# Order of the steps that build the Strassen-Winograd sum planes in Planes.sums

A Trainium2 kernel in Tile, reviewed for correctness before it was run.

## The reference

~~~python
import jax
import jax.numpy as jnp
from jax import lax
import numpy as np
D_MODEL = 1024
BATCH = 1
SEQ = 1024
DEPTH = 1
GRID_W = 64
CTX_LEN = 256
N_HEADS_NA = 8
HEAD_DIM_NA = 64
WIN_H = 8
WIN_W = 16
NA_QCOLS = 16
NA_KCOLS = 32
N_HEADS_MLA = 8
MLA_Q_RANK = 768
MLA_KV_RANK = 256
MLA_NOPE_DIM = 64
MLA_ROPE_DIM = 32
MLA_V_DIM = 64
D_FF = 2816
ROPE_BASE = 10000.0
RMS_EPS = 1e-6
ATTN_QBLOCK = 128
N_MOD = 9
HALF_STEP = 0.5
NA_WIDTH = N_HEADS_NA * HEAD_DIM_NA
MLA_QK_DIM = MLA_NOPE_DIM + MLA_ROPE_DIM
IN_SPLITS = (NA_WIDTH, 2 * NA_WIDTH, 3 * NA_WIDTH, 3 * NA_WIDTH + MLA_Q_RANK,
             3 * NA_WIDTH + MLA_Q_RANK + MLA_KV_RANK,
             3 * NA_WIDTH + MLA_Q_RANK + MLA_KV_RANK + MLA_ROPE_DIM)
IN_COLS = IN_SPLITS[-1] + 2 * D_MODEL
kernel_name = 'hybrid_natten_mla_macaron_block'
def _rmsnorm(x, g):
    x32 = x.astype(jnp.float32)
    y = x32 * lax.rsqrt(jnp.mean(x32 * x32, axis=-1, keepdims=True) + RMS_EPS)
    return y.astype(x.dtype) * g
def _modnorm(x, g_pre, shift, scale):
    return _rmsnorm(x, g_pre) * (1 + scale) + shift
def _residual(x, y, g_post, gate, weight):
    return x + weight * gate * _rmsnorm(y, g_post)
def _swiglu(h, w1, w3, w2):
    return (jax.nn.silu(h @ w1) * (h @ w3)) @ w2
def _axial_angles(n_tokens):
    half = MLA_ROPE_DIM // 4
    freqs = ROPE_BASE ** (-jnp.arange(half, dtype=jnp.float32) / half)
    t = jnp.arange(n_tokens)
    rows = (t // GRID_W).astype(jnp.float32)
    cols = (t % GRID_W).astype(jnp.float32)
    return rows[:, None] * freqs, cols[:, None] * freqs
def _rope_axis(x, ang):
    half = x.shape[-1] // 2
    cos = jnp.cos(ang)[None, :, None, :].astype(x.dtype)
    sin = jnp.sin(ang)[None, :, None, :].astype(x.dtype)
    x1, x2 = x[..., :half], x[..., half:]
    return jnp.concatenate([x1 * cos - x2 * sin, x2 * cos + x1 * sin], axis=-1)
def _axial_rope(x, ang_r, ang_c):
    a = MLA_ROPE_DIM // 2
    return jnp.concatenate([_rope_axis(x[..., :a], ang_r), _rope_axis(x[..., a:], ang_c)], axis=-1)
def _project(h, w_in, b_gate, g_q, g_kv, w_uq, w_ukv):
    B, T, _ = h.shape
    qa, ka, va, cq, ckv, kr, gates = jnp.split(h @ w_in, IN_SPLITS, axis=-1)
    heads = lambda t, n: t.reshape(B, T, n, -1)
    q = heads(_rmsnorm(cq, g_q) @ w_uq, N_HEADS_MLA)
    kv = heads(_rmsnorm(ckv, g_kv) @ w_ukv, N_HEADS_MLA)
    g = jax.nn.sigmoid(gates + b_gate)
    return (heads(qa, N_HEADS_NA), heads(ka, N_HEADS_NA), heads(va, N_HEADS_NA),
            q[..., :MLA_NOPE_DIM], q[..., MLA_NOPE_DIM:],
            kv[..., :MLA_NOPE_DIM], kr[:, :, None, :], kv[..., MLA_NOPE_DIM:],
            g[..., :D_MODEL], g[..., D_MODEL:])
def _mla_q(q_nope, q_rope):
    return jnp.concatenate([q_nope, q_rope], axis=-1)
def _mla_k(k_nope, k_rope):
    k_rope = jnp.broadcast_to(k_rope, k_nope.shape[:-1] + (k_rope.shape[-1],))
    return jnp.concatenate([k_nope, k_rope], axis=-1)
def _attend(q, k, v):
    s = jnp.einsum('bqhd,bkhd->bhqk', q * q.shape[-1] ** -0.5, k).astype(jnp.float32)
    p = jax.nn.softmax(s, axis=-1).astype(v.dtype)
    return jnp.einsum('bhqk,bkhd->bqhd', p, v)
def _blocked_attention(q, k, v):
    B, S, H, dq = q.shape
    qb = q.reshape(B, S // ATTN_QBLOCK, ATTN_QBLOCK, H, dq).swapaxes(0, 1)
    out = lax.map(lambda qq: _attend(qq, k, v), qb)
    return out.swapaxes(0, 1).reshape(B, S, H, v.shape[-1])
def _na_column_tables():
    n_blk = GRID_W // NA_QCOLS
    j = np.arange(n_blk)
    k_start = np.clip(j * NA_QCOLS - WIN_W // 2, 0, GRID_W - NA_KCOLS)
    key_col = k_start[:, None] + np.arange(NA_KCOLS)
    q_col = j[:, None] * NA_QCOLS + np.arange(NA_QCOLS)
    w_start = np.clip(q_col - WIN_W // 2, 0, GRID_W - WIN_W)
    kc = key_col[:, None, :]
    valid = (kc >= w_start[..., None]) & (kc < w_start[..., None] + WIN_W)
    off = np.clip(kc - q_col[..., None], -(WIN_W - 1), WIN_W - 1) + (WIN_W - 1)
    return jnp.asarray(key_col, jnp.int32), jnp.asarray(valid), jnp.asarray(off, jnp.int32)
def _neighbourhood_attention(q, k, v, k_ctx, v_ctx, rpb, n_rows):
    B, S, H, d = q.shape
    kh = min(WIN_H, n_rows)
    n_blk = GRID_W // NA_QCOLS
    n_loc = kh * NA_KCOLS
    key_col, valid, col_off = _na_column_tables()
    grid = lambda t: t.reshape(B, n_rows, GRID_W, H, t.shape[-1])
    qg, kg, vg = grid(q * d ** -0.5), grid(k), grid(v)
    neg = jnp.finfo(jnp.float32).min
    def row(r):
        rs = jnp.clip(r - kh // 2, 0, n_rows - kh)
        q_r = lax.dynamic_index_in_dim(qg, r, axis=1, keepdims=False).reshape(B, n_blk, NA_QCOLS, H, d)
        k_b = jnp.moveaxis(lax.dynamic_slice_in_dim(kg, rs, kh, axis=1)[:, :, key_col], 2, 1)
        v_b = jnp.moveaxis(lax.dynamic_slice_in_dim(vg, rs, kh, axis=1)[:, :, key_col], 2, 1)
        row_off = rs + jnp.arange(kh) - r + (WIN_H - 1)
        bias = rpb[:, row_off[None, None, :, None], col_off[:, :, None, :]]
        s_loc = jnp.einsum('bjqhd,bjakhd->bhjqak', q_r, k_b).astype(jnp.float32) + bias.astype(jnp.float32)
        s_loc = jnp.where(valid[:, :, None, :], s_loc, neg).reshape(B, H, n_blk, NA_QCOLS, n_loc)
        s_ctx = jnp.einsum('bjqhd,bkhd->bhjqk', q_r, k_ctx).astype(jnp.float32)
        p = jax.nn.softmax(jnp.concatenate([s_loc, s_ctx], axis=-1), axis=-1).astype(v.dtype)
        p_loc = p[..., :n_loc].reshape(B, H, n_blk, NA_QCOLS, kh, NA_KCOLS)
        o = (jnp.einsum('bhjqak,bjakhd->bjqhd', p_loc, v_b)
             + jnp.einsum('bhjqk,bkhd->bjqhd', p[..., n_loc:], v_ctx))
        return o.reshape(B, GRID_W, H, v.shape[-1])
    out = lax.map(row, jnp.arange(n_rows))
    return jnp.moveaxis(out, 0, 1).reshape(B, S, H, v.shape[-1])
def _merge(o_na, o_mla, g_na, g_mla, w_o_na, w_o_mla, w_out):
    B, T = o_na.shape[:2]
    y = g_na * (o_na.reshape(B, T, -1) @ w_o_na) + g_mla * (o_mla.reshape(B, T, -1) @ w_o_mla)
    return y @ w_out
def setup_inputs(seed: int = 0) -> dict:
    key = jax.random.key(seed)
    ks = jax.random.split(key, 24)
    nrm = lambda k, shape, s: jax.random.normal(k, shape, jnp.float32) * s
    D = D_MODEL
    return {
        'x': nrm(ks[0], (BATCH, SEQ, D), 1.0),
        'c': nrm(ks[1], (BATCH, D), 1.0),
        'ctx': nrm(ks[2], (BATCH, CTX_LEN, D), 1.0),
        'c_ctx': nrm(ks[3], (D,), 1.0),
        'w_ada': nrm(ks[4], (DEPTH, D, N_MOD * D), 0.5 * D ** -0.5),
        'b_ada': nrm(ks[5], (DEPTH, N_MOD * D), 0.02),
        'norm_g': 1.0 + nrm(ks[6], (DEPTH, 6, D), 0.02),
        'ffn1_w1': nrm(ks[7], (DEPTH, D, D_FF), D ** -0.5),
        'ffn1_w3': nrm(ks[8], (DEPTH, D, D_FF), D ** -0.5),
        'ffn1_w2': nrm(ks[9], (DEPTH, D_FF, D), D_FF ** -0.5),
        'w_in': nrm(ks[10], (DEPTH, D, IN_COLS), D ** -0.5),
        'b_gate': nrm(ks[11], (DEPTH, 2 * D), 0.1),
        'g_q_lora': 1.0 + nrm(ks[12], (DEPTH, MLA_Q_RANK), 0.02),
        'g_kv_lora': 1.0 + nrm(ks[13], (DEPTH, MLA_KV_RANK), 0.02),
        'w_uq': nrm(ks[14], (DEPTH, MLA_Q_RANK, N_HEADS_MLA * MLA_QK_DIM), MLA_Q_RANK ** -0.5),
        'w_ukv': nrm(ks[15], (DEPTH, MLA_KV_RANK, N_HEADS_MLA * (MLA_NOPE_DIM + MLA_V_DIM)), MLA_KV_RANK ** -0.5),
        'rpb': nrm(ks[16], (DEPTH, N_HEADS_NA, 2 * WIN_H - 1, 2 * WIN_W - 1), 0.1),
        'w_o_na': nrm(ks[17], (DEPTH, NA_WIDTH, D), NA_WIDTH ** -0.5),
        'w_o_mla': nrm(ks[18], (DEPTH, N_HEADS_MLA * MLA_V_DIM, D), (N_HEADS_MLA * MLA_V_DIM) ** -0.5),
        'w_out': nrm(ks[19], (DEPTH, D, D), D ** -0.5),
        'ffn2_w1': nrm(ks[20], (DEPTH, D, D_FF), D ** -0.5),
        'ffn2_w3': nrm(ks[21], (DEPTH, D, D_FF), D ** -0.5),
        'ffn2_w2': nrm(ks[22], (DEPTH, D_FF, D), D_FF ** -0.5),
    }
def reference(x, c, ctx, c_ctx, w_ada, b_ada, norm_g, ffn1_w1, ffn1_w3, ffn1_w2, w_in, b_gate,
              g_q_lora, g_kv_lora, w_uq, w_ukv, rpb, w_o_na, w_o_mla, w_out, ffn2_w1, ffn2_w3, ffn2_w2):
    n_lat = x.shape[1]
    n_rows = n_lat // GRID_W
    ang_r, ang_c = _axial_angles(n_lat)
    h_ctx = ctx
    for l in range(DEPTH):
        last = l == DEPTH - 1
        m = jnp.split((jax.nn.silu(c) @ w_ada[l] + b_ada[l])[:, None, :], N_MOD, axis=-1)
        mc = jnp.split(jax.nn.silu(c_ctx) @ w_ada[l] + b_ada[l], N_MOD, axis=-1)
        g = norm_g[l]
        x = _residual(x, _swiglu(_modnorm(x, g[0], m[0], m[1]), ffn1_w1[l], ffn1_w3[l], ffn1_w2[l]),
                      g[1], m[2], HALF_STEP)
        h_ctx = _residual(h_ctx, _swiglu(_modnorm(h_ctx, g[0], mc[0], mc[1]), ffn1_w1[l], ffn1_w3[l], ffn1_w2[l]),
                          g[1], mc[2], HALF_STEP)
        pw = (w_in[l], b_gate[l], g_q_lora[l], g_kv_lora[l], w_uq[l], w_ukv[l])
        qa, ka, va, qn, qr, kn, kr, vb, ga, gb = _project(_modnorm(x, g[2], m[3], m[4]), *pw)
        cqa, cka, cva, cqn, cqr, ckn, ckr, cvb, cga, cgb = _project(_modnorm(h_ctx, g[2], mc[3], mc[4]), *pw)
        o_na = _neighbourhood_attention(qa, ka, va, cka, cva, rpb[l], n_rows)
        k_ctx_mla = _mla_k(ckn, ckr)
        q_mla = _mla_q(qn, _axial_rope(qr, ang_r, ang_c))
        k_mla = jnp.concatenate([k_ctx_mla, _mla_k(kn, _axial_rope(kr, ang_r, ang_c))], axis=1)
        v_mla = jnp.concatenate([cvb, vb], axis=1)
        o_mla = _blocked_attention(q_mla, k_mla, v_mla)
        y = _merge(o_na, o_mla, ga, gb, w_o_na[l], w_o_mla[l], w_out[l])
        x = _residual(x, y, g[3], m[5], 1.0)
        if not last:
            yc = _merge(_attend(cqa, cka, cva), _attend(_mla_q(cqn, cqr), k_ctx_mla, cvb),
                        cga, cgb, w_o_na[l], w_o_mla[l], w_out[l])
            h_ctx = _residual(h_ctx, yc, g[3], mc[5], 1.0)
            h_ctx = _residual(h_ctx, _swiglu(_modnorm(h_ctx, g[4], mc[6], mc[7]), ffn2_w1[l], ffn2_w3[l], ffn2_w2[l]),
                              g[5], mc[8], HALF_STEP)
        x = _residual(x, _swiglu(_modnorm(x, g[4], m[6], m[7]), ffn2_w1[l], ffn2_w3[l], ffn2_w2[l]),
                      g[5], m[8], HALF_STEP)
    return x
_drawn_inputs = setup_inputs
def setup_inputs(seed=0):
    import zlib
    import numpy as np
    out = dict(_drawn_inputs(seed))
    spreads = {}
    factors = {'norm_g': 5.431, 'b_gate': 5.141, 'g_q_lora': 8.0, 'g_kv_lora': 8.0, 'rpb': 8.0}
    for name, (base, spread) in spreads.items():
        noise = np.random.default_rng([zlib.crc32(name.encode()), seed]).standard_normal(out[name].shape)
        drawn = base * np.exp(spread * noise) if base else spread * noise
        out[name] = jnp.asarray(drawn.astype(out[name].dtype))
    for name, factor in factors.items():
        out[name] = (out[name] * factor).astype(out[name].dtype)
    return out
~~~

## The kernel before

This version passed the check below.

Parts that the change does not touch are left out, as marked.

~~~python
from contextlib import ExitStack
from itertools import chain
import concourse.bass as bass
import concourse.tile as tile
from concourse import mybir
from concourse._compat import with_exitstack
F32 = mybir.dt.float32
F32R = mybir.dt.float32r
BF16 = mybir.dt.bfloat16
AF = mybir.ActivationFunctionType
ALU = mybir.AluOpType
AX = mybir.AxisListType
P = 128
D = 1024
DFF = 2816
NF = DFF // P
NLAT = 1024
NCTX = 256
KD = D // P
NH = 8
QR = 768
QK = 96
EPS = 1e-6
MS = QK ** -0.5
GN = 14
TBUFS = 20
LEAD1, LEAD2, PLEAD = 18, 14, 12
NP = NF // 2
NEG = -3.0e38
FMIN = -3.4028235e38
KSTART = (0, 8, 24, 32)
BVAR = (0, 1, 1, 2)
CHUNKS = ((0, 512), (512, 512), (1024, 256))
# ... lines 34 to 36 left out
def hybrid_block(ctx: ExitStack, tc: tile.TileContext, a: dict, out: bass.AP):
    nc = tc.nc
    PSUM = bass.MemoryType.PSUM
    DRAM = bass.MemoryType.DRAM
    cp = ctx.enter_context(tc.tile_pool(name="consts", bufs=1))
    sp = ctx.enter_context(tc.tile_pool(name="stats", bufs=12))
    ps = ctx.enter_context(tc.tile_pool(name="ps", bufs=1, space=PSUM))
    dp = ctx.enter_context(tc.tile_pool(name="scratch", bufs=1, space=DRAM))
# ... lines 45 to 49 left out
    def open_pool(key, name, bufs, side):
        pools[key] = tc.alloc_tile_pool(name=nm(name), bufs=bufs, side=side, reuse_waits="tile")
# ... lines 52 to 54 left out
    def U(dt=F32, key="u"):
        return pools[key].tile([P, 1024], dt, tag="u", name=nm("x" + key))
    def V(dt=F32):
        return U(dt, "v")
    def W(dt=F32R, key="w", n=1024):
        return pools[key].tile([P, n], dt, tag=key, name=nm(key))
    def T2(dt=F32, n=512):
        return pools["t"].tile([P, n], dt, tag="t", name=nm("t"))
    def ST(n=1):
        return sp.tile([P, n], F32, tag=f"st{n}", name=nm("st"))
    def DR(shape):
        n = nm("d")
        return dp.tile(shape, F32, tag=n, name=n)
    PBUFS = {"s": 3, "m": 3, "v": 2}
    def PB(tag):
        return ps.tile([P, 512], F32, tag=tag, name=nm("b" + tag), bufs=PBUFS[tag])
# ... lines 71 to 75 left out
    def const(name, shape, src=None, dt=F32):
        t = cp.tile(shape, dt, tag=name, name=name)
# ... lines 78 to 126 left out
    class Plan:
        def __init__(self):
            self.main, self.side = [], {}
        def step(self, *fs):
            self.main += fs
            return len(self.main)
        def spread(self, steps, first, last):
            for x, f in enumerate(steps):
                self.side.setdefault(first + x * (last - first) // len(steps), []).append(f)
        def run(self):
            for i, f in enumerate(self.main):
# ... lines 138 to 152 left out
    def split_to(hi, lo, src):
        act.copy(hi, src)
        vec.tensor_tensor(lo, src, f32(hi), op=ALU.subtract)
        return hi, lo
    def split(src, n=512, key="u"):
# ... lines 158 to 188 left out
    pool.memset(sc, 0.0)
    mod = [const(f"mod{m}", [P, 2, KD]) for m in range(9)]
    class Ada:
        def __init__(self, m):
            self.m = m
            self.bank = PB("v")
        def load(self, k):
            r = V()
            ld(r, a["wada"][k * P:(k + 1) * P, self.m * D:(self.m + 1) * D])
            return r
        def step(self, k, r):
            for g in range(4):
                mmul(self.bank[32 * g:32 * g + 32, :256], sc[:, k, :], r[:, g * 256:(g + 1) * 256],
                     start=(k == 0), stop=(k == KD - 1))
        def end(self):
            self.rows = T2()
            vec.tensor_copy(self.rows[:, :256], self.bank[:, :256])
            self.turn()
        def turn(self):
            rows = self.rows
            pt = PB("v").rearrange("p (t g c) -> p t g c", t=4, c=32)
            for t in range(2):
                turn_(pt[:, t, :, :], rows[:, t * P:(t + 1) * P], ident)
            b = bada[:, self.m, :].rearrange("p (g t) -> p g t", t=2)
            for v in range(2):
                vec.tensor_tensor(mod[self.m][:, v, :].rearrange("p (g t) -> p g t", t=2),
                                  pt[:, 0:2, :, v].rearrange("p t g -> p g t"), b, op=ALU.add)
    class AdaHalf:
        def __init__(self, m):
            self.m = m
        def load(self, r, k, h):
            ld(r[:, h * 512:(h + 1) * 512],
               a["wada"][k * P:(k + 1) * P, self.m * D + h * 512:self.m * D + (h + 1) * 512])
        def step(self, k, h, r):
            if k == 0:
                self.bank = PB("v")
            for g in range(4):
                mmul(self.bank[32 * g:32 * g + 32, :P], sc[:, k, :], r[:, h * 512 + g * P:h * 512 + (g + 1) * P],
                     start=(k == 0), stop=(k == KD - 1))
        def end(self):
            self.rows = T2()
            vec.tensor_copy(self.rows[:, :P], self.bank[:, :P])
        def turn(self, h, col, g):
            pt = PB("v")
            turn_(pt[:, :P], self.rows[:, :P], ident)
            pv = pt[:, :P].rearrange("p (g c) -> p g c", c=32)
            def one(v):
                x, y = [t[:, v, 4 * h:4 * h + 4] for t in (mod[self.m], col)]
                vec.tensor_tensor(x, pv[:, :, v], bada[:, self.m, 4 * h:4 * h + 4], op=ALU.add)
                vec.scalar_tensor_tensor(y, x, 1.0, ng[:, g, 4 * h:4 * h + 4], op0=ALU.add, op1=ALU.mult)
            one(0)
            return lambda: one(1)
    class AdaSum(Ada):
        def __init__(self, m, wide=False):
            self.m = m
            self.acc = []
            for _ in range(2 if m < 5 else 1):
                t = V() if wide else None
                self.acc.append([t[:, h * 512:(h + 1) * 512] if wide else T2() for h in range(2)])
        def load(self, k, h):
            self.r = getattr(self, "r", {})
            r = self.r[k, h] = T2()
            ld(r, a["wada"][k * P:(k + 1) * P, self.m * D + h * 512:self.m * D + (h + 1) * 512])
        def step(self, k, h):
            r = self.r.pop((k, h))
            for v, t in enumerate(self.acc):
                if k == 0:
                    vec.tensor_scalar(t[h], r, sc[:, k, v:v + 1], None, op0=ALU.mult)
                else:
                    vec.scalar_tensor_tensor(t[h], r, sc[:, k, v:v + 1], t[h], op0=ALU.mult, op1=ALU.add)
        def end(self, v, h, tag):
            pb, s = PB(tag), ST(4)
            for k in range(4):
                turn_(pb[:, k * P:(k + 1) * P], self.acc[v][h][:, k * P:(k + 1) * P], ident)
            vec.tensor_reduce(s, pb.rearrange("p (k c) -> p k c", k=4), axis=AX.X, op=ALU.add)
            vec.tensor_tensor(mod[self.m][:, v, 4 * h:4 * h + 4], s, bada[:, self.m, 4 * h:4 * h + 4], op=ALU.add)
    cols = {}
    def ada_steps(ms, wide=False, tag="v"):
        s = []
        cur = {}
        def step(m, k, h):
            if m not in cur:
                cur[m] = AdaSum(m, wide)
            if k:
                cur[m].step(k - 1, h)
            if k < KD:
                cur[m].load(k, h)
        def end(m, v, h, last):
            cur[m].end(v, h, tag)
            if last and m == 4:
                cols["a1"] = scale_col("a1", 4, 2, 2)
            if last and m == 7:
                cols["a2"] = scale_col("a2", 7, 4, 1)
        for m in ms:
            s += [lambda m=m, k=k, h=h: step(m, k, h) for k in range(KD + 1) for h in range(2)]
            ends = [(v, h) for v in range(2 if m < 5 else 1) for h in range(2)]
            s += [lambda: None] * 2 + [lambda m=m, e=e: end(m, *e, e == ends[-1]) for e in ends]
        return s
    def scale_col(name, m, g, nv):
        t = const(name, [P, 2, KD])
        for v in range(nv):
            vec.scalar_tensor_tensor(t[:, v, :], mod[m][:, v, :], 1.0, ng[:, g, :], op0=ALU.add, op1=ALU.mult)
        return t
    def gate_col(m, g, v, weight):
        col = ST(8)
        vec.scalar_tensor_tensor(col, mod[m][:, v, :], float(weight), ng[:, g, :], op0=ALU.mult, op1=ALU.mult)
        return col
    def gate_rows(col, key="u", tag="s"):
        row = U(key=key)
        for h in range(2):
            pb = PB(tag)
            for k in range(4):
                turn_(pb[:, k * P:(k + 1) * P], col[:, 4 * h + k:4 * h + k + 1].to_broadcast([P, P]), ident)
            act.copy(row[:, h * 512:(h + 1) * 512], pb)
        return row
    def rstd(src, n):
        junk = T2(BF16, 1024)
        ss = ST()
        act.activation(junk[:, :n], src, AF.Square, accum_out=ss)
        r = ST()
        pool.tensor_scalar(ss, ss, 1.0 / n, EPS, op0=ALU.mult, op1=ALU.add)
        pool.tensor_tensor(r, ss, mhalf[:, 0:1], op=ALU.pow)
        return r
    def high_low(hi, lo, t, pb, bias, scale, own):
        act.activation(t, pb, AF.Identity, bias=bias, scale=scale)
        if own:
            act.activation(hi, pb, AF.Identity, bias=bias, scale=scale)
        else:
            vec.tensor_copy(hi, t)
        vec.tensor_tensor(lo, t, f32(hi), op=ALU.subtract)
    def turned_tiles(xs, k):
        pb = PA()
        for i, x in enumerate(xs):
            turn_(pb[:, i * P:(i + 1) * P], x[:, k * P:(k + 1) * P], ident)
        return pb
    def half(us, k):
        return us[k // 2][:, (k % 2) * 512:(k % 2) * 512 + 512]
    class Planes:
        def __init__(self, keys):
            self.f, self.us, self.keys = {}, {}, keys
        def make(self, name):
            key = self.keys[name]
            us = [[U(F32R, key) for _ in range(2)] for _ in range(2)]
            self.us[name] = us
            self.f[name] = [[half(us[hl], k) for hl in range(2)] for k in range(4)]
        def fill0(self, xs, acol, scol, v):
            self.t1 = []
            def step(k):
                if k % 4 == 0:
                    self.make("a11" if k < 4 else "a12")
                if k % 2 == 0:
                    self.t1.append(U(key=self.keys["t1"]))
                pb = turned_tiles(xs, k)
                t = half(self.t1, k)
                high_low(*self.f["a11" if k < 4 else "a12"][k % 4], t, pb, scol[:, v, k:k + 1], acol[:, v, k:k + 1], k % 2)
            return [lambda k=k: step(k) for k in range(KD)]
        def fill1(self, xs, acol, scol, v):
            self.t2 = []
            def step(k):
                if k % 2 == 0:
                    self.t2.append(U(key=self.keys["t2"]))
                if k == 4:
                    self.make("a22")
                pb = turned_tiles(xs, k)
                t = half(self.t2, k)
                b, c = scol[:, v, k:k + 1], acol[:, v, k:k + 1]
                if k >= 4:
                    high_low(*self.f["a22"][k - 4], t, pb, b, c, k % 2)
                else:
                    act.activation(t, pb, AF.Identity, bias=b, scale=c)
            return [lambda k=k: step(k) for k in range(KD)]
        def sums(self):
            def parts(name, src):
                us = self.us[name] = [[], []]
                def one(x):
                    for hl in range(2):
                        us[hl].append(U(F32R, "u" if (name, x, hl) == self.keys.get("u") else self.keys[name]))
                    split_to(us[0][x], us[1][x], src()[x])
                    if x:
                        self.f[name] = [[half(us[hl], k) for hl in range(2)] for k in range(4)]
                return [lambda x=x: one(x) for x in range(2)]
            t11, t12, t21, t22 = [lambda o=o, s=s: getattr(self, s)[o:o + 2] for s, o in
                                  (("t1", 0), ("t1", 2), ("t2", 0), ("t2", 2))]
            def op(eng, out, x, y, o):
                return [lambda i=i: eng.tensor_tensor(out()[i], x()[i], y()[i], op=o) for i in range(2)]
            return (op(vec, t22, t22, t21, ALU.add) + op(vec, t21, t11, t21, ALU.subtract)
                    + op(vec, t11, t22, t11, ALU.subtract) + parts("s2", t11) + parts("s1", t22)
                    + op(vec, t12, t12, t11, ALU.subtract) + parts("s3", t21) + parts("s4", t12))
    class Unit:
        def __init__(self, h, srcs, emit):
            self.h, self.srcs, self.emit = h, srcs, emit
            self.w, self.r = {}, {}
            self.led, self.fix = False, None
        def load(self, x, key="u"):
            if x < 2 and callable(self.srcs[x]):
                self.r[x] = U(key=key)
                self.srcs[x](self.r[x])
            elif x < 2:
                self.r[x] = load(self.srcs[x], key=key)
            elif self.led:
                self.m1 = T2()
                ld(self.m1, self.md)
        def load_half(self, o):
            if o == 0:
                self.r[0] = U()
            ld(self.r[0][:, o * 512:(o + 1) * 512], self.srcs[0][:, o * 512:(o + 1) * 512])
        def split(self, name, key="u"):
            b = {"11": (0, 0), "21": (0, 1), "12": (1, 0), "22": (1, 1)}
            if name in b:
                x, o = b[name]
                src = self.r[x][:, o * 512:(o + 1) * 512]
            else:
                src = self.t[int(name[1]) - 1]
            self.w[name] = split(src, key=key)
        def sum(self, i):
            if i == 1:
                self.t = []
            q = {f"{r}{c}": self.r[c - 1][:, (r - 1) * 512:r * 512] for r in (1, 2) for c in (1, 2)}
            x, y = {1: ("12", "11"), 2: ("22", 0), 3: ("22", "12"), 4: ("21", 1)}[i]
            t = T2()
            vec.tensor_tensor(t, q[x], q[y] if isinstance(y, str) else self.t[y], op=ALU.subtract)
            self.t.append(t)
        def all_steps(self):
            names = (() if self.led else ("11", "21")) + ("t2", "t1", "t3", "22", "t4")
            return [lambda n=n: self.split(n) for n in names]
        def before(self):
            first = {} if self.led else {"p7": lambda: self.split("11"), "p4": lambda: self.split("21")}
            return [("p5", lambda: self.sum(1)), ("p7", lambda: self.sum(2)), ("p7", lambda: self.split("t2")),
                    ("p3", lambda: self.split("t1")), ("p3", lambda: self.sum(3)), ("p4", lambda: self.split("t3"))] \
                + list(first.items())
        def within(self):
            return [("p6", lambda: self.sum(4)), ("p6", lambda: self.split("22")), ("p5", lambda: self.split("t4"))]
        def prod(self, bank, left, right, start, f=None):
            hi, lo = self.w[right]
            left = (f or self.h.f)[left]
            open_group[0] = True
            for k in range(4):
                c = slice(k * P, (k + 1) * P)
                mm3(bank, [hi[:, c], lo[:, c]], left[k], start and k == 0, k == 3)
            open_group[0] = False
        def first(self, f=None, bank="m"):
            self.x = PB(bank)
            self.prod(self.x, "a11", "11", True, f)
            self.m1 = T2()
            act.copy(self.m1, self.x)
            if self.led:
                self.md = DR([P, 512])
                store(self.md, self.m1)
        def second(self, f=None, done=True):
            self.prod(self.x, "a12", "21", False, f)
            if done:
                self.emit(0, 0, self.x, True)
        def rest(self):
            def p6():
                self.y = PB("s")
                self.prod(self.y, "s2", "t2", True)
                if self.fix is not None:
                    vec.tensor_scalar(self.m1, self.m1, self.fix, None, op0=ALU.add)
                self.u2 = T2()
                vec.tensor_tensor(self.u2, self.y, self.m1, op=ALU.add)
            def p5():
                self.z = PB("v")
                self.prod(self.z, "s1", "t1", True)
                self.u3 = T2()
                vec.tensor_tensor(self.u3, self.z, self.m1, op=ALU.add)
            def p7():
                self.prod(self.y, "s3", "t3", False)
                vec.tensor_tensor(self.u3, self.u3, self.y, op=ALU.add)
                self.emit(1, 1, self.u3, False)
            def p3():
                self.prod(self.z, "s4", "22", False)
                vec.tensor_tensor(self.u2, self.u2, self.z, op=ALU.add)
                self.emit(1, 0, self.u2, False)
            def p4():
                self.prod(self.y, "a22", "t4", False)
                vec.tensor_tensor(self.m1, self.m1, self.y, op=ALU.add)
                self.emit(0, 1, self.m1, False)
            self.names = ["p6", "p5", "p7", "p3", "p4"] if self.led else ["first", "p6", "second", "p5", "p7", "p3", "p4"]
            p = dict(first=self.first, second=self.second, p6=p6, p5=p5, p7=p7, p3=p3, p4=p4)
            return [p[n] for n in self.names]
    def lead_main(units):
        main = []
        for x in range(0, len(units), 2):
            for u in units[x:x + 2]:
                u.led = True
            main += [u.first for u in units[x:x + 2]] + [u.second for u in units[x:x + 2]]
        return main
    def plan_leads(plan, units, n, ahead=0):
        at = len(plan.main)
        for x in range(0, n, 2):
            two = units[x:x + 2]
            o = at + 2 * x
            if x > ahead:
                plan.spread([lambda u=u: u.load(0) for u in two], max(at, o - 8), max(at, o - 8) + 2)
                plan.spread([lambda u=u, n=n: u.split(n) for n in ("11", "21") for u in two], o - 4, o)
        plan.step(*lead_main(units[:n]))
    def plan_quarters(plan, quarters, p, o):
        made = []
        def run(x):
            if not made:
                made.extend(quarters.steps(p))
            made[x]()
        for x in range(4):
            plan.spread([lambda x=x: run(x)], o + x + 1, o + x + 2)
    def plan_rest(plan, units, quarters=None):
        for i, u in enumerate(units):
            o = len(plan.main)
            e = plan.step(*u.rest())
            if quarters:
                if i % 2 and u.led:
                    plan.spread([lambda p=i // 2: quarters.back(p)], o, o + 1)
                elif i % 2 == 0 and i:
                    plan_quarters(plan, quarters, i // 2 - 1, o)
            at = lambda n: o + u.names.index(n)
            for n, f in (u.within() if i else []) + (units[i + 1].before() if i + 1 < len(units) else []):
                plan.spread([f], at(n), at(n) + 1)
            if i + 2 < len(units):
                plan.spread([lambda v=units[i + 2], x=x: v.load(x) for x in (2, 0, 1)], e - 3, e)
    def plan_first_rest(plan, units, early, first, last):
        plan.spread([lambda x=x: units[0].load(x) for x in range(2)], early, early + 1)
        plan.spread([lambda i=i: units[0].sum(i) for i in range(1, 5)], early + 2, early + 4)
        plan.spread(units[0].all_steps(), first, last)
        plan.spread([lambda: units[0].load(2)] + [lambda x=x: units[1].load(x) for x in (2, 0, 1)], last - 2, last)
    class Rows:
        def __init__(self):
            self.us = [T2(F32R) for _ in range(KD)]
        def get(self, k, lo=0, n=NCTX):
            return [self.us[k][:, o + lo:o + lo + n] for o in (0, NCTX)]
        def fill(self, xs, acol, scol):
            def step(k):
                pb = turned_tiles(xs, k)
                t = T2()[:, :NCTX]
                high_low(*self.get(k), t, pb[:, :NCTX], scol[:, 1, k:k + 1], acol[:, 1, k:k + 1], True)
            return [lambda k=k: step(k) for k in range(KD)]
    def residual_steps(y, r_src, grow, normal, dst=None, key="v", after=None, by=None):
        s = {}
        def zero():
            s["x"] = U(key=key)
            ld(s["x"], r_src)
        def one():
            s["r"] = rstd(y, D)
        def two():
            vec.scalar_tensor_tensor(y, y, s["r"], grow(), op0=ALU.mult, op1=ALU.mult)
            vec.tensor_tensor(y, y, s["x"], op=ALU.add)
            if after:
                after()
        def three():
            s["r"] = rstd(y, D)
        def four():
            x = s["x"] if after else y
            if by is vec:
                vec.tensor_scalar(x, y, s["r"], None, op0=ALU.mult)
            else:
                act.activation(x, y, AF.Copy, scale=s["r"])
            dst.append(x)
        return [zero, one, two] + ([three, four] if normal else [])
    def plan_chains(plan, at, slot, chains):
        for t in sorted(at, key=lambda t: -at[t]):
            for x, f in zip(slot if isinstance(slot, tuple) else (-1, 0, 0, slot, 2 * slot), chains(t)):
                plan.spread([f], at[t] + x, at[t] + x + 1)
    class Quarters:
        def __init__(self):
            self.d = {n: DR([NP, P, 512]) for n in ("a11", "a12", "a22", "s1", "s2", "s3", "s4")}
            self.y = [{} for _ in range(NP)]
        def take(self, p, i, ci, y):
            n = "a" + "12"[ci] + "12"[i]
            self.y[p][n] = y
            if n != "a21":
                store(self.d[n][p], y)
        def back(self, p):
            t = self.y[p]["a11"] = T2()
            ld(t, self.d["a11"][p])
        def steps(self, p):
            y = self.y[p]
            def s1():
                y["s1"] = T2()
                vec.tensor_tensor(y["s1"], y["a21"], y["a22"], op=ALU.add)
                store(self.d["s1"][p], y["s1"])
            def s3():
                vec.tensor_tensor(y["a21"], y["a11"], y["a21"], op=ALU.subtract)
                store(self.d["s3"][p], y["a21"])
            def s2():
                vec.tensor_tensor(y["a11"], y["s1"], y["a11"], op=ALU.subtract)
                store(self.d["s2"][p], y["a11"])
            def s4():
                vec.tensor_tensor(y["a12"], y["a12"], y["a11"], op=ALU.subtract)
                store(self.d["s4"][p], y["a12"])
                self.y[p] = None
            return [s1, s3, s2, s4]
    class WeightQuarters:
        def __init__(self, w2):
# ... lines 580 to 591 left out
        def sums(self, p):
            w = {n: self.r.pop((p, n)) for n in ("w11", "w12", "w22", "w21")}
            def one(n, x, y, out):
                vec.tensor_tensor(w[out], w[x], w[y], op=ALU.subtract)
                store(self.d[n][p], w[out])
            return [lambda a=a: one(*a) for a in (("t1", "w12", "w11", "w11"), ("t3", "w22", "w12", "w12"),
# ... lines 598 to 608 left out
    class Down7:
        ORDER = (("a11", "w11"), ("a12", "w21"), ("s2", "t2"), ("s1", "t1"), ("s4", "w22"), ("s3", "t3"), ("a22", "t4"))
        TAIL, K = 5, NP
# ... lines 612 to 699 left out
    class ContextQuarters:
        CHUNKS = ((0, 4), (4, 4), (8, 3))
        AT = dict(a11=(0, 0), a21=(0, 1), a12=(0, 2), a22=(0, 3), s1=(1, 0), s3=(1, 1), s2=(1, 2), s4=(1, 3))
# ... lines 703 to 709 left out
        def sums(self, p):
            y, z = self.y.pop(p), T2()
            q = {n: (y, z)[o][:, j * P:(j + 1) * P] for n, (o, j) in self.AT.items()}
            for out, x, y_, op in (("s1", "a21", "a22", ALU.add), ("s3", "a11", "a21", ALU.subtract),
                                   ("s2", "s1", "a11", ALU.subtract), ("s4", "a12", "s2", ALU.subtract)):
                vec.tensor_tensor(q[out], q[x], q[y_], op=op)
            for o, t in enumerate((y, z)):
# ... lines 717 to 723 left out
    class Down7Context(Down7):
        TAIL = 3
        BANKS = ("mmmvv", None, "sssmm", "mvvss", "smmvv", "mmmvv", None)
# ... lines 727 to 789 left out
    def first_steps(ts, xs):
# ... lines 791 to 794 left out
        return [lambda t=t: one(t) for t in ts]
    h1 = Planes(dict(a11="u", a12="u", a22="u", s1="v", s2="v", s3="v", s4="v", t1="u", t2="v"))
    quarters1, wq1, cq1 = Quarters(), WeightQuarters(a["f1w2"]), ContextQuarters()
    units1 = up_units(h1, a["f1w1"], a["f1w3"], quarters1)
    RAW = 4
# ... lines 800 to 843 left out
    r2 = first_mean(first_stats(x2, False))
    s3 = first_stats(x3, True)
    first_norm(x1, r1)
    r3 = first_mean(s3)
    first_norm(x2, r2)
    first_norm(x3, r3)
# ... lines 850 to 876 left out
    def scaled_high(k):
        hi, lo = Raw.f["a11" if k < 4 else "a12"][k % 4]
        act.activation(hi, pb0[k], AF.Copy, scale=a0[:, 0, k:k + 1])
        vec.scalar_tensor_tensor(lo, pb0[k], a0[:, 0, k:k + 1], f32(hi), op0=ALU.mult, op1=ALU.subtract)
    def scaled(k):
        act.activation(half(h1.t1, k), pb0[k], AF.Copy, scale=a0[:, 0, k:k + 1])
    def turned(ks):
        for k in ks:
            pb0.append(turned_tiles(head, k))
    vec.tensor_tensor(units1[0].w["11"][1], units1[0].r[0][:, 0:512], f32(units1[0].w["11"][0]), op=ALU.subtract)
    for k in range(4):
        scaled_high(k)
# ... lines 889 to 905 left out
    def shift_planes(ks):
        for k in ks:
# ... lines 908 to 911 left out
            act.activation(hi, t, AF.Identity, bias=mod[0][:, 0, k:k + 1])
            vec.scalar_tensor_tensor(lo, t, mod[0][:, 0, k:k + 1], f32(hi), op0=ALU.add, op1=ALU.subtract)
    def shift_tokens(k):
        t = half(h1.t1, k)
# ... lines 916 to 1050 left out
    ready = {0: [], 1: [], 2: []}
    h2 = Planes(dict(a11="u", a12="u", a22="u", s1="v", s2="v", s3="v", s4="v", t1="v", t2="v", u=("s4", 1, 1)))
    def chain1(t):
        ci = 0 if t < 4 else 1 if t < 8 else 2
# ... lines 1055 to 1076 left out
    def emit_q(i, ci, x, bank):
# ... lines 1078 to 1087 left out
        def low():
            vec.tensor_tensor(lv, tv, f32(hv), op=ALU.subtract)
            store(qas[i][:, 1, c0:c0 + 512], f32(lo))
        later(high)
    def emit_k(i, c0, n, x, bank=True):
# ... lines 1093 to 1097 left out
        def low():
            vec.tensor_tensor(lo, x, f32(hi), op=ALU.subtract)
            for o in range(2):
                store(kas[i][o][:, 1 - o, c0:c0 + n], f32(lo))
# ... lines 1102 to 1190 left out
    class ContextPlanes:
        QUARTERS = ("a11", "a21", "a12", "a22")
        def __init__(self):
            self.d = {n: DR([P, 512]) for n in self.QUARTERS + ("s1", "s2", "s3", "s4")}
            self.x, self.y = {}, {}
            self.both = None
# ... lines 1197 to 1213 left out
        def sums(self):
            y = self.y
            def one(n, x, z, op, into):
                y[n] = y[into] if into else T2()
                vec.tensor_tensor(y[n], y[x], y[z], op=op)
                store(self.d[n], y[n])
            return [lambda a=a: one(*a) for a in (("s1", "a21", "a22", ALU.add, None), ("s3", "a11", "a21", ALU.subtract, "a21"),
                                                  ("s2", "s1", "a11", ALU.subtract, "a11"),
                                                  ("s4", "a12", "s2", ALU.subtract, "a12"))]
        def place(self, n):
            if self.both is None:
# ... lines 1225 to 1233 left out
    class Values7:
        ORDER = (("a11", "w11"), ("a12", "w21"), ("s2", "t2"), ("s3", "t3"), ("a22", "t4"), ("s1", "t1"), ("s4", "w22"))
        BANKS = ("mmmvv", None, "sssmm", "mvvss", None, "smmvv", None)
        N, TAIL = 400, 3
# ... lines 1238 to 1254 left out
        def sum(self, j, i):
            x, w21, w22 = self.q[j]
            w11, w12 = x[:, 0:400], x[:, 400:800]
            o, p, q = ((w11, w12, w11), (w12, w22, w12), (w22, w22, w11), (w21, w21, w22))[i]
            vec.tensor_tensor(o, p, q, op=ALU.subtract)
            if i == 2:
                store(self.d13[j], x, 0)
# ... lines 1262 to 1373 left out
    class OutWeights(WeightQuarters):
# ... lines 1375 to 1384 left out
        def sum(self, p, i):
            x, y = self.r[p]
            w11, w21, w12, w22 = x[:, 0:512], x[:, 512:1024], y[:, 0:512], y[:, 512:1024]
            n, o, b, c = (("t1", w11, w12, w11), ("t3", w12, w22, w12), ("t2", w22, w22, w11), ("t4", w21, w21, w22))[i]
            vec.tensor_tensor(o, b, c, op=ALU.subtract)
            store(self.d[n][p], o)
    wqo = OutWeights()
# ... lines 1392 to 1452 left out
    def spill(pb, rows, n, dst, c0, scale=1.0):
        hi, lo = T2(F32R), T2(F32R)
        if scale == 1.0:
            act.copy(hi[:rows, :n], pb[:rows, :n])
            vec.tensor_tensor(lo[:rows, :n], pb[:rows, :n], f32(hi[:rows, :n]), op=ALU.subtract)
        else:
            act.activation(hi[:rows, :n], pb[:rows, :n], AF.Copy, scale=scale)
            vec.scalar_tensor_tensor(lo[:rows, :n], pb[:rows, :n], scale, f32(hi[:rows, :n]),
                                           op0=ALU.mult, op1=ALU.subtract)
        store(dst[0, :, c0:c0 + n], f32(hi[:rows, :n]), 3)
        store(dst[1, :, c0:c0 + n], f32(lo[:rows, :n]), 3)
    def tiles_of(ci):
        return range(CHUNKS[ci][0] // P, sum(CHUNKS[ci]) // P)
    def latent_cols(ci, d0, d1, lat, key, cn):
        n = CHUNKS[ci][1]
        for d in range(d0, d1):
# ... lines 1469 to 1475 left out
            act.activation(hi, pb[:, :n], AF.Copy, scale=gqkv[:, d:d + 1])
            vec.scalar_tensor_tensor(lo, pb[:, :n], gqkv[:, d:d + 1], f32(hi), op0=ALU.mult, op1=ALU.subtract)
            cn.append((hi, lo))
            yield
# ... lines 1480 to 1547 left out
    def kv_heads(ci, cn):
# ... lines 1549 to 1555 left out
        for i, t in enumerate(tiles_of(ci)):
# ... lines 1557 to 1562 left out
            act.copy(vv[:, :, 0:64], pv)
            vec.tensor_tensor(vv[:, :, 64:128], pv, f32(vv[:, :, 0:64]), op=ALU.subtract)
            store(vs[t * P:(t + 1) * P, :], f32(v))
            yield
# ... lines 1567 to 1592 left out
    def query_cols(ci, d):
# ... lines 1594 to 1598 left out
        act.activation(hi, x, AF.Copy, scale=gqkv[:, d:d + 1])
        vec.scalar_tensor_tensor(lo, x, gqkv[:, d:d + 1], f32(hi), op0=ALU.mult, op1=ALU.subtract)
        cqn[ci].append((hi, lo))
    cqx, query_two = {}, [None]
# ... lines 1603 to 1629 left out
    EARLY, AHEAD = 3, 3
# ... lines 1631 to 1659 left out
    def head_out(pv, n, h, hi, lo, shape):
# ... lines 1661 to 1676 left out
        nc.gpsimd.tensor_copy(hi[b:b + 64], o)
        nc.gpsimd.tensor_tensor(lo[b:b + 64], o, f32(hi[b:b + 64]), op=ALU.subtract)
    sums, held = {}, [None]
    def wide(n):
# ... lines 1681 to 1696 left out
    class NaItem:
        def __init__(self, head, j):
            self.head, self.j, self.n = head, j, 4 * head.h + j
        def scores(self):
# ... lines 1701 to 1703 left out
            if self.n < EARLY:
                t = pools["f"].tile([P, 1280], F32, tag="f", name=nm("xf"))
# ... lines 1706 to 1733 left out
        def values(self):
# ... lines 1735 to 1739 left out
            def turned(blocks, oh, ol):
# ... lines 1741 to 1747 left out
                nc.scalar.copy(oh, src)
                nc.vector.tensor_tensor(ol, src, f32(oh), op=ALU.subtract)
            def local():
                t = (T2(F32R), T2(F32R))
# ... lines 1752 to 1791 left out
    class MlaItem:
# ... lines 1793 to 1826 left out
        def values(self):
            hd, b, prl, prc, h = self.head, self.b, self.prl, self.prc, self.head.h
            pv = []
            def part(g):
# ... lines 1831 to 1837 left out
                nc.scalar.copy(t[0], pb)
                nc.vector.tensor_tensor(t[1], pb, f32(t[0]), op=ALU.subtract)
                def w():
                    if g == 0:
# ... lines 1842 to 1868 left out
    LAG = 2
# ... lines 1870 to 1898 left out
    class FirstMerge:
# ... lines 1900 to 1902 left out
        BLOCKS = ((0, 0), (1, 0), (0, 1))
# ... lines 1904 to 1921 left out
    for n in range(len(todo)):
        ahead = chain(*[start(x) for x in (range(EARLY, AHEAD + 1) if n == 0 else (n + AHEAD,))])
        for i in range(3):
            if n == len(todo) - 6 + i:
                fm.load(i)
            if n == len(todo) - 5 + i:
                fm.split(i)
        parts = started[n].values()
        soft_n, soft[:] = list(soft), []
        for x, part in enumerate(parts):
            pending.append(part())
            for _ in range(-(-len(soft_n) // (len(parts) - x))):
                soft_n.pop(0)()
            for _ in range(5 // len(parts)):
                next(ahead, None)
            if n % 4 == 0 and x == 2 and n // 4 + 1 < 2 * NH:
# ... lines 1938 to 1985 left out
    class MergeQuarters(Quarters):
        K = 4
        def __init__(self):
            self.d = {n: DR([self.K, P, 512]) for n in ("a22", "s1", "s2", "s3", "s4")}
            self.y = [{} for _ in range(self.K)]
            self.f = {}
# ... lines 1992 to 1998 left out
    class Out7(Down7):
        TAIL, K = 3, 4
        BANKS = ("mmmv", None, "sssv", "mmmv", None, "sssv", None)
# ... lines 2002 to 2081 left out
    x2s = DR([NLAT, D])
    h3 = Planes(dict(a11="u", a12="u", a22="u", s1="v", s2="v", s3="v", s4="v", t1="v", t2="v", u=("s4", 1, 1)))
    ready = {0: [], 1: []}
    quarters2, wq2 = Quarters(), WeightQuarters(a["f2w2"])
# ... lines 2086 to 2177 left out
def _layouts(inputs):
    import numpy as np
    A = np.ascontiguousarray
# ... lines 2181 to 2201 left out
    d["wc"] = A(np.stack([kp(w[:, 1536 + 352 * c:1536 + 352 * (c + 1)]) for c in range(3)]))
    parts = lambda w, k, c: A(np.concatenate([y.reshape(k, P, -1) for y in np.split(w.reshape(k, P, NH, -1), [c], -1)], -1))
    d["wuq"] = parts(g["w_uq"], 6, 64)
    d["wukv"] = parts(g["w_ukv"], 2, 64)
    d["wo"] = mt(np.concatenate([g["w_o_na"].reshape(512, D), g["w_o_mla"].reshape(512, D)], 0))
    wo = g["w_out"].reshape(D, D)
# ... lines 2208 to 2235 left out
def kernel(**inputs):
# ... lines 2237 to 2240 left out
    aps = {k: nc.dram_tensor(f"in_{k}", v.shape, mybir.dt.from_np(v.dtype), kind="ExternalInput").ap()
           for k, v in arrays.items()}
    o = nc.dram_tensor("out_x", (NLAT, D), F32, kind="ExternalOutput").ap()
# ... lines 2244 to 2248 left out
~~~

## The change

The step list that forms and splits the sum planes s1 to s4 is reordered near its end. The two subtractions that produce s4's source are interleaved with the two steps that split s3, so a vector subtraction sits between splits that need both the scalar and vector engines. s3's first half is thereby made one step sooner. The arithmetic and the length of the list stay the same.

~~~diff
--- before.py
+++ after.py
@@ -370,11 +370,12 @@
             t11, t12, t21, t22 = [lambda o=o, s=s: getattr(self, s)[o:o + 2] for s, o in
                                   (("t1", 0), ("t1", 2), ("t2", 0), ("t2", 2))]
             def op(eng, out, x, y, o):
                 return [lambda i=i: eng.tensor_tensor(out()[i], x()[i], y()[i], op=o) for i in range(2)]
+            last, s3 = op(vec, t12, t12, t11, ALU.subtract), parts("s3", t21)
             return (op(vec, t22, t22, t21, ALU.add) + op(vec, t21, t11, t21, ALU.subtract)
                     + op(vec, t11, t22, t11, ALU.subtract) + parts("s2", t11) + parts("s1", t22)
-                    + op(vec, t12, t12, t11, ALU.subtract) + parts("s3", t21) + parts("s4", t12))
+                    + [last[0], s3[0], last[1], s3[1]] + parts("s4", t12))
     class Unit:
         def __init__(self, h, srcs, emit):
             self.h, self.srcs, self.emit = h, srcs, emit
             self.w, self.r = {}, {}
~~~

## The check

The check is the build for the chip, then a run in the instruction-level simulator with its race detector on. The run must end, and the outputs must be finite and agree with the reference within bounds. The ways it can end:

A. it passes
B. a data race: two accesses to the same memory (SBUF, PSUM or DRAM) that nothing orders, a PSUM bank conflict among them
C. a semaphore race: a wait that different increments can meet, or an increment or clear that is not ordered with a wait and can change what the wait sees
D. deadlock or hang: instructions wait on each other for ever, whether the build finds the cycle, the simulator stops, or the run times out
E. NaN or inf turns up in an output or on the way
F. wrong values: finite, but they differ from the reference by more than the check allows
G. a read of memory that was never written or still holds another tile's data, or an access out of bounds
H. the build refuses the kernel: no space, an operand or instruction that the hardware rules do not allow, or a check of the builder such as low-precision accumulation
I. the chip stops the program with an error

## The review, before the run

**What moves.** Both versions return 16 closures.
- Indices 0–9 are unchanged: t22, t21, t11, then the s2 and s1 splits.
- Old 10–13 were t12[0], t12[1], s3[0], s3[1].
- New 10–13 are t12[0], s3[0], t12[1], s3[1], from `[last[0], s3[0], last[1], s3[1]]`.
- s4 stays at 14–15.

Only t12[1] and s3[0] change places.

**Data dependences.** The t12 step computes `t12[i] = t12[i] - t11[i]` in place. An s3 step reads `t21[x]` and writes two fresh tiles through `split_to`. t21 was finalised at indices 2–3, before t11 was overwritten at 4–5. The swapped steps share no tile, so values are bit-identical. s4 reads t12 at 14–15, after both subtractions at 10 and 12.

**Python side.** `parts` sets `self.us[name] = [[], []]` when called, and `parts("s3", t21)` is now called before s2 and s1. Each name has its own list, so this is harmless. The tiles are created inside `one(x)`, when the step runs. `self.f["s3"]` is set when x is 1, still at index 13, so p7's lookup of `"s3"` has the same deadline under any spread of the whole list. `last` and `s3` are locals; the outer `s3 = first_stats(...)` is untouched. The lambdas bind `x=x` and `i=i`.

**Ordering between engines.** `act.copy(hi, src)` feeds `vec.tensor_tensor(lo, src, f32(hi), ...)`. The Trainium skill's VectorE page says that even a same-engine read after write needs a semaphore. Here every operand is a tracked pool tile, so those waits are generated from the accesses. No manual semaphore, DRAM tile or PSUM bank is in the changed steps.

**Slots, h1.** t1 is in "u" and t2 in "v". After s1, "v" holds t21 (2), s2 (4) and s1 (4), which is 10. s3[0] brings it to 12. t12 and t11 are not in that tag, so the swap does not raise the "v" peak. In "u", t11[1] is released one step later.

**Slots, h2 and h3.** t1 and t2 are both in "v".
- After s1: t11 2, t12 2, t21 2, s2 4, s1 4, which is 14.
- Old: both t12 steps drop it to 12; s3[0] peaks at 14; s3[1] peaks at 15.
- New: t12[0] gives 13; s3[0] peaks at 15 and falls to 14; t12[1] gives 13; s3[1] peaks at 15.
- s4[0] then peaks at 16 in both orders. s4[1] also peaks at 16, because `u=("s4", 1, 1)` puts its low tile in "u".

The overall peak from these planes is unchanged at 16, so the pool that served the old order is large enough.

**Deadlock.** The risk is s3[0] waiting for t11[1]'s slot while t12[1], its last reader, now follows it in code. t12[1] writes in place, takes no slot and depends only on earlier work. The scheduler may issue it while s3[0] waits, so that edge closes no cycle. The same holds for a "u" load that waits for t11[1] in h1. The order of first writes among the sum tiles is unchanged. Only their position against other "v" tiles in the plan can shift, by one spread step.

**Least trust.** The callers of `sums()` are left out. If one slices the list at 12, s3[0] would move into the earlier group and take two "v" slots sooner, ahead of other "v" tiles. If one of those had to be written before a slot could be freed, the build would find a cycle. Nothing shown slices it, and `plan.spread` on the whole list moves a step by at most one position.

**Also safe.** Shapes and dtypes are unchanged, and every sum tile is fully written before it is read. The matmul group flags are in `prod`, which is untouched.

Chances: A 91%, B 1%, C 0.5%, D 4.5%, E 0.5%, F 1%, G 0.5%, H 0.8%, I 0.2%.

Forecast: A

## The result

The version passed the check.

## An earlier try

An earlier version of this change deadlocked:

~~~text
DeadlockException: Deadlock detected!
Tile xv_1739_8897 (needed by I-8899, InstTensorTensor from kernel.py::92) is waiting for a slot of tag 'u' of pool 'wide_1' (bufs=16); all of that tag's slots are held by xv_1533_7928, xv_1546_8003, xv_1561_8075, xv_1570_8136, xv_1641_8465, xv_1708_8782, xv_1709_8783, xv_1716_8809, xv_1717_8810, xv_1724_8840, xv_1725_8841, xv_1730_8867, xv_1731_8868, xv_1736_8892, xv_1737_8893, xv_1738_8896.
If the tiles on a line above must be live at the same time, raise bufs= for their tag or give some of them another tag.
  line 2244, in kernel: with tile.TileContext(nc) as tc:
~~~

From that version to this one:

~~~diff
--- before.py
+++ after.py
@@ -365,21 +365,22 @@
                         us[hl].append(U(F32R, "u" if (name, x, hl) == self.keys.get("u") else self.keys[name]))
                     split_to(us[0][x], us[1][x], src()[x])
                     if x:
                         self.f[name] = [[half(us[hl], k) for hl in range(2)] for k in range(4)]
                 return [lambda x=x: one(x) for x in range(2)]
             t11, t12, t21, t22 = [lambda o=o, s=s: getattr(self, s)[o:o + 2] for s, o in
                                   (("t1", 0), ("t1", 2), ("t2", 0), ("t2", 2))]
             def op(eng, out, x, y, o):
                 return [lambda i=i: eng.tensor_tensor(out()[i], x()[i], y()[i], op=o) for i in range(2)]
+            last, s3 = op(vec, t12, t12, t11, ALU.subtract), parts("s3", t21)
             return (op(vec, t22, t22, t21, ALU.add) + op(vec, t21, t11, t21, ALU.subtract)
                     + op(vec, t11, t22, t11, ALU.subtract) + parts("s2", t11) + parts("s1", t22)
-                    + parts("s3", t21) + op(vec, t12, t12, t11, ALU.subtract) + parts("s4", t12))
+                    + [last[0], s3[0], last[1], s3[1]] + parts("s4", t12))
     class Unit:
         def __init__(self, h, srcs, emit):
             self.h, self.srcs, self.emit = h, srcs, emit
             self.w, self.r = {}, {}
             self.led, self.fix = False, None
         def load(self, x, key="u"):
             if x < 2 and callable(self.srcs[x]):
                 self.r[x] = U(key=key)
                 self.srcs[x](self.r[x])
~~~

## Why

**Values and ordering.** Against the passing version, only two closures change places: `t12[1] - t11[1]` and the first split of s3. The subtraction reads and writes t12[1] and reads t11[1]. The split reads t21[0] and writes two fresh tiles. They share no tile, so the numbers cannot differ. s4 still reads t12 only after both subtractions, because `parts("s4", t12)` stays last. No PSUM, DRAM or hand-written semaphore is involved.

**Slots are the place that could break, and the earlier try shows how.** That try had `parts("s3", t21)` entirely ahead of the t12 subtractions, and it deadlocked on a pool with `bufs=16`. The 16 holders match the h2 and h3 layout, where t1 and t2 are both keyed "v":
- xv_1533, xv_1546, xv_1561 and xv_1570: four tiles, the number of t11 plus t12.
- xv_1641: one tile, which fits t21[1]. By then t22 was released by the s1 splits and t21[0] by s3[0].
- xv_1708/1709, 1716/1717, 1724/1725 and 1730/1731: four adjacent pairs, the hi and lo tiles of s2 and s1.
- xv_1736/1737: the pair of s3[0].
- xv_1738: the hi tile of s3[1].

The sum is 4 + 1 + 8 + 2 + 1 = 16. The waiter, xv_1739, follows xv_1738 directly. It is needed by an InstTensorTensor, which is the subtraction in `split_to` that writes lo. These roles are inferred from the count and the numbering; the message does not print them.

In code order, the waiter stands in s3[1]. The last readers of t11[0] and t11[1] are the t12 subtractions, which came after it. So the waiter needed a 17th slot while two tiles waited for readers placed behind it.

**The passing order by count.** After s1 there are 14 tiles.
- `last[0]` releases t11[0], leaving 13.
- `s3[0]` takes two, reaching 15, and releases t21[0], leaving 14.
- `last[1]` releases t11[1], leaving 13.
- `s3[1]` reaches 15 and ends at 14.
- s4[0] reaches 16 and drops to 15.
- s4[1] reaches exactly 16, because `u=("s4", 1, 1)` sends its lo tile to "u".

By this count one release of t11 before `s3[1]` is the minimum; the version after the change has both. Dropping the `u` entry would bring s4[1] to 17 (not run).

**What stays open.** In the earlier try the t12 subtractions took no slot and their inputs look complete, yet they did not rescue the waiter. The message does not say what kept them back. The waiter and the subtractions are both vector instructions, which is suggestive only. The callers of `sums()` are left out; the pass shows that their placement tolerates the swap. Whether the interleaving saves time is not shown.

## On a chip

The slot assignment is settled at the build, so this slot deadlock would not first appear on a chip; that rests on the tool message, which is raised at `with tile.TileContext(nc) as tc:`. The Trainium skill's VectorE page says that the drain between two vector instructions does not by itself make a read after write on that engine safe, and no chip run is shown in which the generated waits of the new order were exercised.

## The review in hindsight

The forecast was right, and the slot count decided it: 14 tiles after s1, 15 at each s3 step, 16 at s4, within what the old order already needed.

One step was unsupported, though it did not change the outcome. The Deadlock paragraph said of t12[1], "The scheduler may issue it while s3[0] waits, so that edge closes no cycle." This assumed that a ready instruction placed later in code would get past a blocked one. The earlier try shows that this need not happen. There the t12 subtractions, equally free of any slot need, stood after the blocked lo subtraction of s3[1], and the build still reported a deadlock. By the count above, s3[0] fits in the pool without that release, so the new order does not depend on it.

The review also did not try the neighbouring order, both s3 steps before both subtractions. Its own numbers, 14 + 2 − 1 + 2, give 17 for that order. The old order's pass proves room for 16 of these tiles and no more, so this would have marked that order as the one the old pass does not cover.

## What to carry to other kernels

When steps that allocate tiles are reordered against steps that only release them, recount the live tiles of the tag after every step, including the moment inside a split when hi and lo are both live and the source is not yet free. Here the order with both t11 releases after both s3 splits needed, by this count, 17 slots of 16 and deadlocked, while the interleaved order passed.
